# A change to a kernel

A Trainium2 kernel in Tile. Each change is traced through the code before it is run; then its result is given, and at the end why.

## The inputs

From the reference program:

~~~python
D_MODEL = 1024
BATCH = 1
SEQ = 1024
DEPTH = 1
HEAD_DIM = 64
N_Q_HEADS = 8
N_KV_HEADS = 2
WINDOW = 128
ATT_BLOCK = 128
N_BUCKETS = 32
MAX_DISTANCE = 128
REC_HEADS = 4
REC_KEY_DIM = 128
REC_VAL_DIM = 128
REC_CHUNK = 64
D_FF = 2816
PLE_DIM = 256
EPS = 1e-6
ATT_Q_W = N_Q_HEADS * HEAD_DIM
ATT_KV_W = N_KV_HEADS * HEAD_DIM
REC_K_W = REC_HEADS * REC_KEY_DIM
REC_V_W = REC_HEADS * REC_VAL_DIM
IN_W = ATT_Q_W + 2 * ATT_KV_W + 2 * REC_K_W + 2 * REC_V_W + 2 * D_MODEL
kernel_name = "hybrid_swa_hgrn2_macaron_block"
_drawn_inputs = setup_inputs
def setup_inputs(seed: int = 0) -> dict:
    key = jax.random.key(seed)
    ks = jax.random.split(key, 24)
    f32 = jnp.float32
    def nrm(k, shape, scale):
        return jax.random.normal(k, shape, f32) * scale
    def gain(k, shape):
        return 1.0 + 0.05 * jax.random.normal(k, shape, f32)
    return {
        "x": nrm(ks[0], (BATCH, SEQ, D_MODEL), 1.0),
        "p": nrm(ks[1], (DEPTH, BATCH, SEQ, PLE_DIM), 1.0),
        "rel_bias": nrm(ks[2], (N_BUCKETS, N_Q_HEADS), 0.5),
        "lb_param": nrm(ks[3], (DEPTH + 1, REC_K_W), 1.0),
        "norm_ffn1": gain(ks[4], (DEPTH, D_MODEL)),
        "w_ffn1_in": nrm(ks[5], (DEPTH, D_MODEL, 2 * D_FF), D_MODEL ** -0.5),
        "w_ffn1_out": nrm(ks[6], (DEPTH, D_FF, D_MODEL), D_FF ** -0.5),
        "norm_mix": gain(ks[7], (DEPTH, D_MODEL)),
        "w_in": nrm(ks[8], (DEPTH, D_MODEL, IN_W), D_MODEL ** -0.5),
        "attn_sinks": nrm(ks[9], (DEPTH, N_Q_HEADS), 1.0),
        "rec_norm": gain(ks[10], (DEPTH, REC_VAL_DIM)),
        "w_att_proj": nrm(ks[11], (DEPTH, ATT_Q_W, D_MODEL), ATT_Q_W ** -0.5),
        "w_rec_proj": nrm(ks[12], (DEPTH, REC_V_W, D_MODEL), REC_V_W ** -0.5),
        "w_out": nrm(ks[13], (DEPTH, D_MODEL, D_MODEL), D_MODEL ** -0.5),
        "norm_ffn2": gain(ks[14], (DEPTH, D_MODEL)),
        "w_ffn2_in": nrm(ks[15], (DEPTH, D_MODEL, 2 * D_FF), D_MODEL ** -0.5),
        "w_ffn2_out": nrm(ks[16], (DEPTH, D_FF, D_MODEL), D_FF ** -0.5),
        "norm_ple": gain(ks[17], (DEPTH, D_MODEL)),
        "w_ple_gate": nrm(ks[18], (DEPTH, D_MODEL, D_MODEL), D_MODEL ** -0.5),
        "w_ple_proj": nrm(ks[19], (DEPTH, PLE_DIM, D_MODEL), PLE_DIM ** -0.5),
        "norm_final": gain(ks[20], (D_MODEL,)),
    }
def setup_inputs(seed=0):
    import zlib
    import numpy as np
    out = dict(_drawn_inputs(seed))
    spreads = {}
    factors = {'norm_ffn1': 2.678,
     'attn_sinks': 8.0,
     'rec_norm': 3.9,
     'norm_ffn2': 3.284,
     'norm_ple': 54.312,
     'rel_bias': 3.733}
    for name, (base, spread) in spreads.items():
        noise = np.random.default_rng([zlib.crc32(name.encode()), seed]).standard_normal(out[name].shape)
        drawn = base * np.exp(spread * noise) if base else spread * noise
        out[name] = __import__('jax').numpy.asarray(drawn.astype(out[name].dtype))
    for name, factor in factors.items():
        out[name] = (out[name] * factor).astype(out[name].dtype)
    return out
~~~

## The kernel

This version passes the check below. Parts that the changes do not touch are left out, as marked.

~~~python
from contextlib import ExitStack
import concourse.bass as bass
import concourse.tile as tile
from concourse import bass_utils, mybir
from concourse._compat import with_exitstack
F32 = mybir.dt.float32
F32R = mybir.dt.float32r
I32 = mybir.dt.int32
AF = mybir.ActivationFunctionType
ALU = mybir.AluOpType
AX = mybir.AxisListType
P = 128
T = 1024
HB = 512
D = 1024
DC = D // P
DFF = 2816
FC = DFF // P
# ... lines 19 to 23 left out
NB = T // P
HALVES = (slice(0, HB), slice(HB, T))
R_FFN1, R_MIX, R_FFN2, R_PLE, R_FINAL, R_LB0, R_LB1, R_REC = 0, 8, 16, 24, 32, 40, 44, 48
N_ROWS = 49
class InOrder:
    def __init__(self, tc, engine):
        self.tc, self.engine = tc, engine
# ... lines 31 to 35 left out
class Engines:
    def __init__(self, tc):
        self.tensor, self.sync, self.gpsimd = tc.nc.tensor, tc.nc.sync, tc.nc.gpsimd
        self.scalar, self.vector = InOrder(tc, tc.nc.scalar), InOrder(tc, tc.nc.vector)
@with_exitstack
def kernel_body(ctx: ExitStack, tc: tile.TileContext, x, p, rel_bias, lb_param, norm_ffn1, w_ffn1_in,
                      w_ffn1_out, norm_mix, w_in, attn_sinks, rec_norm, w_att_proj, w_rec_proj, w_out,
                      norm_ffn2, w_ffn2_in, w_ffn2_out, norm_ple, w_ple_gate, w_ple_proj, norm_final,
                      c_ident, c_onehot, c_negrow, c_levels, out):
    nc = Engines(tc)
# ... lines 46 to 51 stand in the diff
    dram = ctx.enter_context(tc.tile_pool(name="dram", bufs=1, space=bass.MemoryType.DRAM))
    def blk(dt=F32, name="blk"):
        return blk_pool.tile([P, T], dt, name=name, tag="blk")
    def scr(name="scr"):
        return scr_pool.tile([P, HB], F32, name=name, tag="scr")
    def bank():
        return psum.tile([P, HB], F32, name="ps", tag="ps")
    def f32(t):
        return t.bitcast(F32)
    ident = const.tile([P, P], F32, name="ident")
    nc.sync.dma_start(ident, c_ident)
    levels = const.tile([P, 320], I32, name="levels")
    warm = const.tile([P, 1], F32, name="warm")
    nc.vector.memset(warm, 0.0)
    nc.scalar.activation(warm, warm, AF.Silu)
    def split(src, dt_hi, dt_lo, hi_eng=None, lo_eng=None):
# ... lines 68 to 73 stand in the diff
        return lambda raw: nc.sync.dma_start(raw.rearrange("p (k c) -> p k c", c=P), cols(*a, **kw))
    def load_aq(i):
        def load(raw):
            rv = raw.rearrange("p (k j c) -> p k j c", j=2, c=64)
            for j in range(2):
                nc.sync.dma_start(rv[:, :, j, :], cols(w_in[0], C_AQ + (4 * j + i) * 64, 64))
        return load
    def load_att_proj(c):
        def load(raw):
            for j in range(2):
                nc.sync.dma_start(
                    raw[64 * j:64 * j + 64, :].rearrange("p (k c) -> p k c", c=P),
                    w_att_proj[0, 256 * j:256 * j + 256, c * P:(c + 1) * P].rearrange("(k p) c -> p k c", p=64))
# ... lines 87 to 96 stand in the diff
    HEAD = (("ri", C_RI), ("rf", C_RF), ("rq", C_RQ), ("rg", C_RG))
    GATES = [f"g{n}{c}" for c in range(DC) for n in "ab"]
    MIX = ["av", "ak", "aq0", "aq1", *GATES[0:3], "aq2", *GATES[3:6], "aq3"]
    MIX += [f"{n}{hh}" for hh in range(4) for n, _ in HEAD] + GATES[6:]
    def plan_mix():
        c0 = {f"{n}{hh}": c + hh * P for hh in range(4) for n, c in HEAD}
        c0.update({f"g{n}{c}": (C_GA, C_GB)["ab".index(n)] + c * P for c in range(DC) for n in "ab"})
        c0.update({"av": C_AV, "ak": C_AK})
        for key in MIX:
            yield key, DC, load_aq(int(key[2])) if key[:2] == "aq" else load_cols(w_in[0], c0[key])
# ... lines 107 to 113 stand in the diff
            for c in range(DC):
# ... lines 115 to 152 stand in the diff
        return (wh, xs[k][0]), (wh, xs[k][1]), (wl, xs[k][0])
    side = []
    def side_step():
        if side:
            side[0][0] -= 1
            if side[0][0] == 0:
                side.pop(0)[1]()
    def gemm_steps(w, kc, xs, ps):
        for k in range(kc):
            for n, (wk, xk) in enumerate(passes(w, k, xs)):
                for b in range(2):
                    nc.tensor.matmul(ps[b], wk, xk[:, HALVES[b]], start=(k == 0 and n == 0),
# ... lines 165 to 170 stand in the diff
        for _ in gemm_steps(w, kc, xs, ps):
            pass
        return ps
    def sums(acc, nt=NB):
        v = small.tile([P, nt], F32, name="st_v", tag="st_v")
        for t0 in range(0, nt, 4):
            n = min(4, nt - t0)
            ps = bank()
            for t in range(n):
                nc.tensor.transpose(ps[:, t * P:(t + 1) * P], acc[:, (t0 + t) * P:(t0 + t + 1) * P], ident)
            nc.vector.tensor_reduce(v[:, t0:t0 + n], ps[:, 0:n * P].rearrange("p (t q) -> p t q", q=P), AX.X,
                                    ALU.add)
        return v
    def rsqrt_steps(v, n_feat, nt=NB):
        nc.vector.tensor_scalar(v, v, 1.0 / n_feat, EPS, ALU.mult, ALU.add)
        bits = small.tile([P, nt], I32, name="st_b", tag="st_b")
        nc.vector.tensor_scalar(bits, v.bitcast(I32), -0.5, 1597463007.0, ALU.mult, ALU.add)
        r = bits.bitcast(F32)
        nc.vector.tensor_scalar_mul(v, v, -0.5)
        for _ in range(3):
            yield
# ... lines 192 to 195 left out
            nc.vector.scalar_tensor_tensor(rn, r2, 1.5, r, ALU.add, ALU.mult)
            r = rn
        return r
    def rsqrt(v, n_feat, nt=NB):
        steps = rsqrt_steps(v, n_feat, nt)
        while True:
            try:
                next(steps)
            except StopIteration as e:
                return e.value
    def stats(acc, n_feat, nt=NB):
        return rsqrt(sums(acc, nt), n_feat, nt)
    def bcast(r, name):
        rb = blk(name=name)
        for b in range(2):
            ps = bank()
            for t in range(4):
                nc.tensor.transpose(ps[:, t * P:(t + 1) * P], r[:, 4 * b + t:4 * b + t + 1].to_broadcast([P, P]),
                                    ident)
            nc.scalar.copy(rb[:, HALVES[b]], ps)
        return rb
    R = {}
    def stats_later(acc, first_at=5, then=3):
        def first():
            R["r"] = stats(acc, D)
        def second():
            R["rstd"] = bcast(R["r"], "rstd")
        R.pop("rstd", None)
        side.extend([[first_at, first], [then, second]])
    def add_square(acc, h, c):
        if c == 0:
            nc.scalar.activation(acc, h, AF.Square)
        else:
            for b, sl in enumerate(HALVES):
                sq = scr("sq")
                nc.scalar.activation(sq, h[:, sl], AF.Square)
                (nc.vector if b and c == DC - 1 else nc.gpsimd).tensor_add(acc[:, sl], acc[:, sl], sq)
    def prep(h, gcol, name):
        hi = blk(F32R, name + "h")
        lo = blk(F32R, name + "l")
        for sl in HALVES:
            nc.scalar.activation(hi[:, sl], h[:, sl], AF.Copy, scale=gcol)
        for sl in HALVES:
            nc.vector.scalar_tensor_tensor(lo[:, sl], h[:, sl], gcol, f32(hi)[:, sl], ALU.mult, ALU.subtract)
# ... lines 240 to 256 stand in the diff
    nc.sync.dma_start(rows[R_LB0:R_LB0 + 8, :], lb_param.rearrange("l (c q) -> (l c) q", q=P))
    nc.sync.dma_start(rows[R_REC:R_REC + 1, :], rec_norm)
    nc.sync.dma_start(levels, c_levels)
    rel_t = const.tile([32, 8], F32, name="rel_t")
    nc.sync.dma_start(rel_t, rel_bias)
    onehot = blk(name="onehot")
    nc.sync.dma_start(onehot[0:32, 0:384], c_onehot)
    nc.sync.dma_start(onehot[0:8, 384:768], c_negrow)
    sinks = const.tile([P, 8], F32, name="sinks")
    nc.sync.dma_start(sinks, attn_sinks.to_broadcast([P, 8]))
    pcol = const.tile([P, N_ROWS], F32, name="pcol")
    def gain(r, c):
        return pcol[:, r + c:r + c + 1]
# ... lines 270 to 312 stand in the diff
        nc.vector.tensor_copy(pcol[:, DC:], ps[:, DC:N_ROWS])
    lb = const.tile([P, 4], F32, name="lb")
    lb1 = const.tile([P, 4], F32, name="lb1")
    reld = dram.tile([8, P * 384], F32, name="reld")
    def parameters():
        small_params()
        ps = bank()
        nc.tensor.matmul(ps[0:8, 0:384], rel_t, onehot[0:32, 0:384], start=True, stop=True)
        relrow = small.tile([8, 384], F32, name="relrow", bufs=1)
# ... lines 322 to 324 left out
        lbm = small.tile([P, 4], F32, name="lbm", bufs=1)
        nc.vector.tensor_max(lbm, pcol[:, R_LB0:R_LB0 + 4], pcol[:, R_LB1:R_LB1 + 4])
        lbe = small.tile([P, 2, 4], F32, name="lbe", bufs=1)
        for j, r in enumerate((R_LB0, R_LB1)):
            nc.vector.tensor_sub(lbe[:, j, :], pcol[:, r:r + 4], lbm)
        nc.scalar.activation(lbe, lbe, AF.Exp)
        lbs = small.tile([P, 4], F32, name="lbs", bufs=1)
        nc.vector.tensor_add(lbs, lbe[:, 0, :], lbe[:, 1, :])
# ... lines 333 to 400 stand in the diff
    def proj_task(key):
        w = weights(key)
        ps = [bank(), bank()]
        yield from gemm_steps(w, DC, xg, ps)
        deferred.append(lambda: projected(key, ps))
    def projected(key, ps):
        if key in GATES:
            j, c = "ab".index(key[1]), int(key[2:])
            for b, sl in enumerate(HALVES):
                o = scr("gl")
                nc.vector.tensor_mul(o, ps[b], R["rstd"][:, sl])
                nc.sync.dma_start(gspill[j, c, :, sl], o)
        elif key[:2] in ("aq", "ak"):
            o = [[blk(F32R, key) for _ in range(1 if key[1] == "q" else 2)] for _ in range(2)]
            for b, sl in enumerate(HALVES):
                t = scr("qk")
                nc.vector.tensor_mul(t, ps[b], R["rstd"][:, sl])
                for j in range(2):
                    (stack_q if key[1] == "q" else stack_k)(t, o[j], j, sl)
            tasks[key] = o
        else:
            o = blk(name=key)
            for b, sl in enumerate(HALVES):
                nc.vector.tensor_mul(o[:, sl], ps[b], R["rstd"][:, sl])
            tasks[key] = o
    def rows_of(j):
        return slice(64 * j, 64 * j + 64), slice(64 - 64 * j, 128 - 64 * j)
    def stack_q(t, o, j, sl):
        own, other = rows_of(j)
        nc.scalar.copy(o[0][own, sl], t[own, :])
        nc.vector.tensor_sub(o[0][other, sl], t[own, :], f32(o[0])[own, sl])
    def stack_k(t, o, j, sl):
        own, other = rows_of(j)
        nc.scalar.copy(o[0][own, sl], t[own, :])
        nc.scalar.copy(o[0][other, sl], t[own, :])
        nc.vector.tensor_sub(o[1][own, sl], t[own, :], f32(o[0])[own, sl])
        nc.vector.tensor_sub(o[1][other, sl], t[own, :], f32(o[0])[own, sl])
    def pump(n):
        while n and queue:
            try:
                next(queue[0])
                n -= 1
            except StopIteration:
                queue.pop(0)
    def need(name):
        while name not in tasks:
            if not queue:
                flush()
            pump(1)
        return tasks.pop(name)
    def to_tok(src, name):
# ... lines 452 to 462 left out
    for j in range(2):
        src = bass.AP(reld.tensor, reld.offset + j * 4 * P * 384 + 127, [[383, P], [P * 384, 4], [1, 256]])
# ... lines 465 to 470 left out
    def attention(i, u, q, dst):
# ... lines 472 to 474 left out
        for j in range(2):
# ... lines 476 to 486 left out
            if n0 == 0:
                nc.vector.memset(sv[:, j, 0, 0:P], NEG)
                nc.vector.scalar_tensor_tensor(sv[:, j, 0, P:], pv[:, 0, P:], ATT_SCALE, bj[:, P:],
                                               ALU.mult, ALU.add)
                nc.vector.scalar_tensor_tensor(sv[:, j, 1, :], pv[:, 1, :], ATT_SCALE, bj, ALU.mult, ALU.add)
            else:
                nc.vector.scalar_tensor_tensor(
                    sv[:, j], pv, ATT_SCALE, bj.rearrange("p (o k) -> p o k", o=1).to_broadcast([P, 2, 256]),
                    ALU.mult, ALU.add)
# ... lines 496 to 504 left out
        for j in range(2):
            for m in range(2):
                nc.scalar.activation(sv[:, j, m, :], sv[:, j, m, :], AF.Exp, bias=nm4[:, j, m:m + 1],
                                     accum_out=den[:, j, m:m + 1])
# ... lines 509 to 511 left out
        nc.vector.tensor_tensor(
            out=s.rearrange("p (a k) -> p a k", k=256), in0=s.rearrange("p (a k) -> p a k", k=256),
            in1=den.rearrange("p j (n o) -> p (j n) o", o=1).to_broadcast([P, 4, 256]), op=ALU.mult)
        yield
        sts = []
        for j in range(2):
            pt = bank()
            for a in range(4):
                if n0 == 0 and a == 0:
                    continue
                nc.tensor.transpose(pt[:, a * P:(a + 1) * P], s[:, (4 * j + a) * P:(4 * j + a + 1) * P], ident)
            a0 = P if n0 == 0 else 0
            st = scr("pT")
            nc.scalar.copy(st[:, a0:], pt[:, a0:])
            sts.append(st)
        yield
        po = bank()
        for j in range(2):
            st = sts[j]
            for m in range(2):
                n = n0 + m
                ks = [kb for kb in range(2) if n - 1 + kb >= 0]
                for kb in ks:
                    nc.tensor.matmul(po[64 * j:64 * j + 64, m * P:(m + 1) * P],
                                     av[:, (n - 1 + kb) * P + 64 * j:(n - 1 + kb) * P + 64 * j + 64],
# ... lines 537 to 547 stand in the diff
        if step < 16:
            i, u = divmod(step, 4)
            if u == 0:
                q = aq.pop(0) if i == 0 else need(f"aq{i}")
                o = blk(name="att")
                outs.append(o)
            units.append(attention(i, u, q, o))
            next(units[step])
            pump(2)
        if 1 <= step <= 16:
            next(units[step - 1])
            pump(2)
        if step >= 2:
            next(units[step - 2], None)
            pump(2)
    def hgrn(hh):
# ... lines 564 to 567 left out
        k = blk(name="rk")
        for sl in HALVES:
            nc.scalar.activation(f[:, sl], f[:, sl], AF.Sigmoid)
            nc.vector.tensor_scalar(f[:, sl], f[:, sl], lb1[:, hh:hh + 1], lb[:, hh:hh + 1], ALU.mult, ALU.add)
            nc.vector.tensor_scalar(k[:, sl], f[:, sl], -1.0, 1.0, ALU.mult, ALU.add)
        nc.scalar.activation(rg, rg, AF.Sigmoid)
        yield
        vtok = to_tok(vT, "ri")
        yield
        at = blk(name="at")
        for b in range(2):
            ps = bank()
            for t in range(4):
                cs = slice((4 * b + t) * P, (4 * b + t + 1) * P)
                nc.tensor.matmul(ps[:, t * P:(t + 1) * P], k[:, cs], q[:, cs], start=True, stop=True)
            nc.vector.tensor_tensor(
                out=at[:, HALVES[b]].rearrange("p (c t) -> p c t", t=P), in0=ps.rearrange("p (c t) -> p c t", t=P),
                in1=ident.rearrange("p (o t) -> p o t", o=1).to_broadcast([P, 4, P]), op=ALU.mult)
        def upper(x, b):
            return x.rearrange("p (n x b) -> p n x b", x=2, b=b)[:, :, 1, :]
        def fold(x, b, side, factor):
            n = T // b // 2
            v = x.rearrange("p (n x b) -> p n x b", x=2, b=b)[:, :, side, :]
            w = factor[:, 0:2 * n].rearrange("p (n x) -> p n x", x=2)[:, :, 1 - side:2 - side]
            (nc.gpsimd if side else nc.vector).tensor_tensor(out=v, in0=v, in1=w.to_broadcast([P, n, b]), op=ALU.mult)
        def double(factor, n):
            fn = decays[:, T - 2 * n:T - n]
            v = factor[:, 0:2 * n].rearrange("p (n x) -> p n x", x=2)
            nc.vector.tensor_tensor(out=fn.rearrange("p (n x) -> p n x", x=1), in0=v[:, :, 0:1],
                                    in1=v[:, :, 1:2], op=ALU.mult)
# ... lines 598 to 627 left out
        def two_levels(b):
            tiles = [blk(name="q48") for _ in range(2)]
            F[2 * b] = double(F[b], T // b // 2)
            def part(i, g):
                return tiles[i][:, 0:768].rearrange("p (s g u) -> p s g u", g=3, u=32)[:, :, g, :]
# ... lines 633 to 681 left out
        ps = bank()
# ... lines 683 to 690 left out
        qs, ks = q, k
# ... lines 692 to 708 left out
        for b in range(2):
            ps = bank()
            for t in range(4):
                c = 4 * b + t
                cs = slice(c * P, (c + 1) * P)
# ... lines 714 to 716 left out
            nc.scalar.copy(o[:, HALVES[b]], ps)
        sq = blk(name="rsq")
        nc.scalar.activation(sq, o, AF.Square)
        yield
        r = stats(sq, P)
        yield
        yield
        rr = bcast(r, "rrstd")
        nc.gpsimd.tensor_mul(rg, rg, rr)
        nc.vector.scalar_tensor_tensor(o, o, gain(R_REC, 0), rg, ALU.mult, ALU.mult)
        recs.append(o)
    recs = []
    for hh in range(4):
        for _ in hgrn(hh):
            pump(2)
    atts = [split_blk(a, "as") for a in outs]
    recs = [split_blk(a, "rs") for a in recs]
    while queue:
        pump(1)
    def load_gates(c):
        g = [blk(name="gate") for _ in range(2)]
# ... lines 738 to 740 left out
    flush()
    ms = []
    gts = [load_gates(0), load_gates(1)]
    def merge(pa, pb, g):
        mh, ml = blk(F32R, "mh"), blk(F32R, "ml")
# ... lines 746 to 748 left out
        for b, sl in enumerate(HALVES):
# ... lines 750 to 752 left out
        for b, sl in enumerate(HALVES):
            nc.scalar.copy(mh[:, sl], ga[:, sl])
        for b, sl in enumerate(HALVES):
            nc.vector.tensor_sub(ml[:, sl], ga[:, sl], f32(mh)[:, sl])
        ms.append((mh, ml))
    for c in range(DC):
        if c + 2 < DC:
            gts.append(load_gates(c + 2))
# ... lines 761 to 788 stand in the diff
        nc.sync.dma_start(prow[c].rearrange("p (t q) -> p t q", q=P),
                          p[0, 0, :, c * P:(c + 1) * P].rearrange("(t p) q -> p t q", p=P))
    wpraw = [blk(name="wpraw") for _ in range(2)]
    for k in range(2):
        nc.sync.dma_start(wpraw[k], w_ple_proj[0, k * P:(k + 1) * P, :])
    wps, pt, orow = [], [], {}
    def embed():
        for k in range(2):
            wps.append(split_blk(wpraw[k], "wp"))
        for j in range(2):
            ph, pl = blk(F32R, "ph"), blk(F32R, "pl")
            for b, sl in enumerate(HALVES):
                ps = bank()
                for t in range(4):
                    nc.tensor.transpose(ps[:, t * P:(t + 1) * P],
                                        prow[j][:, (4 * b + t) * P:(4 * b + t + 1) * P], ident)
                split(ps, ph[:, sl], pl[:, sl])
            pt.append((ph, pl))
    def product(w, kc, xs, sl):
        ps = bank()[:, 0:sl.stop - sl.start]
        for k in range(kc):
            for n, (wk, xk) in enumerate(passes(w, k, xs)):
                nc.tensor.matmul(ps, wk, xk[:, sl], start=(k == 0 and n == 0), stop=(k == kc - 1 and n == 2))
            side_step()
        return ps
    def turn(c, t0, n, hg):
        ps = bank()
        for t in range(n):
            nc.tensor.transpose(ps[:, t * P:(t + 1) * P], hg[:, t * P:(t + 1) * P], ident)
        for t in range(n):
            (nc.scalar.copy if t % 2 else nc.vector.tensor_copy)(
                orow[t0 + t][c // 4][:, c % 4 * P:(c % 4 + 1) * P], ps[:, t * P:(t + 1) * P])
    def final(t0, n, acc):
        v = sums(acc, n)
        yield
        r = yield from rsqrt_steps(v, D, n)
        for t in range(n):
            yield
            o = orow.pop(t0 + t)
            nc.scalar.activation(o[0], o[0], AF.Copy, scale=r[:, t:t + 1])
            nc.vector.tensor_scalar_mul(o[1], o[1], r[:, t:t + 1])
            for b, sl in enumerate(HALVES):
                nc.sync.dma_start(out[0, (t0 + t) * P:(t0 + t + 1) * P, sl], o[b])
    class Unit:
        def __init__(self, c, t0, n, acc, key, fetch):
            self.c, self.t0, self.n, self.acc, self.key, self.fetch = c, t0, n, acc, key, fetch
            self.sl, self.width = slice(t0 * P, (t0 + n) * P), n * P
        def gate(self):
            if self.key not in ws:
                ws[self.key] = weights(self.key)
            self.pg = product(ws[self.key], DC, xg, self.sl)
        def proj(self):
            c = self.c
            self.pp = bank()[:, 0:self.width]
            for k in range(2):
                for i, (j, m) in enumerate(((0, 0), (0, 1), (1, 0))):
                    nc.tensor.matmul(self.pp, wps[k][j][:, c * P:(c + 1) * P], pt[k][m][:, self.sl],
                                     start=(k + i == 0), stop=(k + i == 3))
        def add(self, meanwhile=lambda: None):
            c, acc = self.c, self.acc
            h = hT[c][:, self.sl]
            g = scr("g")[:, 0:self.width]
            nc.vector.tensor_mul(g, self.pg, R["rstd"][:, self.sl])
# ... lines 852 to 856 left out
            self.hg = scr("hg")[:, 0:self.width]
            sq = acc if c == 0 else scr("sq")[:, 0:self.width]
            nc.scalar.activation(sq, h, AF.Square)
            if c == DC - 1:
                nc.vector.tensor_scalar_mul(self.hg, h, gain(R_FINAL, c))
            else:
                nc.scalar.activation(self.hg, h, AF.Copy, scale=gain(R_FINAL, c))
            meanwhile()
            if c == DC - 1:
                nc.vector.tensor_add(acc, acc, sq)
            elif c:
                nc.gpsimd.tensor_add(acc, acc, sq)
        def end(self):
            if self.c == 0:
                for t in range(self.n):
                    if self.t0:
                        orow[self.t0 + t] = [hT[2 * (self.t0 - 4 + t) + b][:, 0:HB] for b in range(2)]
                    else:
                        o = blk(name="orow")
                        orow[t] = [o[:, sl] for sl in HALVES]
            turn(self.c, self.t0, self.n, self.hg)
            if self.c == DC - 1:
                finals.append(final(self.t0, self.n, self.acc))
# ... lines 880 to 886 stand in the diff
        us.append(Unit(c, 4 + 2 * g, 2, fa[1][:, 2 * g * P:(2 * g + 2) * P], keys[DC + c],
                       keys[DC + c + 1] if g == 0 and c < DC - 1 else None))
    finals = []
    def finish(wait=False):
        for f in finals:
            for _ in f:
                if not wait:
                    break
    for i, u in enumerate(us[:-1]):
        u.gate()
# ... lines 897 to 904 left out
        if u.fetch:
            ws[u.fetch] = weights(u.fetch)
    us[-2].proj()
    us[-2].add()
    side.append([4, lambda: (us[-3].end(), finish(), finish())])
    us[-1].gate()
# ... lines 911 to 919 left out
def _constants():
    import numpy as np
    ident = np.eye(P, dtype=np.float32)
# ... lines 923 to 925 left out
    bucket = np.where(n < 16, n, np.minimum(large, 31))
    valid = (dist >= 0) & (dist < 128)
    onehot = ((np.arange(32)[:, None] == bucket[None, :]) & valid[None, :]).astype(np.float32)
    negrow = np.broadcast_to(np.where(valid, 0.0, NEG).astype(np.float32), (8, 384))
    s = np.arange(P)[:, None]
    lev = []
    def mask(width, b, low):
        u = np.arange(width).reshape(-1, 2, b)[:, 1, :].reshape(-1)[None, :]
        lev.append(((s % width) // (2 * b) == u // (2 * b)) & low)
# ... lines 935 to 942 left out
def kernel(**inputs):
# ... lines 944 to 950 left out
    for name, a in [(n, inputs[n]) for n in _INS] + _constants():
        a = _np.ascontiguousarray(a)
        arrays[f"in_{name}_dram"] = a
        args.append(nc.dram_tensor(f"in_{name}_dram", a.shape, _mybir.dt.from_np(a.dtype),
                                   kind="ExternalInput").ap())
    args.append(nc.dram_tensor("out_0_dram", (1, T, D), F32, kind="ExternalOutput").ap())
# ... lines 957 to 960 left out
~~~

## The check

Each version is built for the chip and then run in the instruction-level simulator with its race detector on. The run must end, and the outputs must be finite and agree with the reference within bounds. A version can fail by a data race, a semaphore race, a deadlock, NaN or inf, wrong values, a read of memory that it has not written, or a refusal by the build. The simulator fills memory that was never written with NaN and refuses most reads of bytes that still belong to an earlier tile. Tile gives a tile its slot at its first write; tiles of one tag take their slots in the order in which the code first writes them, while other ready work may be reordered; a deadlock over slots is found when the kernel is built.

## Change 1, to the kernel above

~~~diff
--- before.py
+++ after.py
@@ -46,6 +46,7 @@
     const = ctx.enter_context(tc.tile_pool(name="const", bufs=1))
     blk_pool = ctx.enter_context(tc.tile_pool(name="blk", bufs=38))
     stage = ctx.enter_context(tc.tile_pool(name="stage", bufs=3))
+    wpool = ctx.enter_context(tc.tile_pool(name="wpool", bufs=7))
     scr_pool = ctx.enter_context(tc.tile_pool(name="scr", bufs=5))
     small = ctx.enter_context(tc.tile_pool(name="small", bufs=3))
     psum = ctx.enter_context(tc.tile_pool(name="psum", bufs=8, space=bass.MemoryType.PSUM))
@@ -68,6 +69,7 @@
         (hi_eng or nc.scalar.copy)(dt_hi, src)
         (lo_eng or nc.vector).tensor_sub(dt_lo, src, f32(dt_hi))
     GROUPS = (6, 6, 5, 5)
+    PAIRED = (0, 4, 1, 5, 2, 6, 3, 7)
     def cols(w, c, n=P, k0=0, kc=DC):
         return w[k0 * P:(k0 + kc) * P, c:c + n].rearrange("(k p) c -> p k c", p=P)
     def load_cols(*a, **kw):
@@ -87,10 +89,10 @@
         return load
     def plan_ffn(n, w_up, w_down):
         f0 = 0
+        for f in range(FC):
+            yield f"gate{n}.{f}", DC, load_cols(w_up, f * P)
+            yield f"up{n}.{f}", DC, load_cols(w_up, DFF + f * P)
         for gn in GROUPS:
-            for f in range(f0, f0 + gn):
-                yield f"gate{n}.{f}", DC, load_cols(w_up, f * P)
-                yield f"up{n}.{f}", DC, load_cols(w_up, DFF + f * P)
             for c in range(DC):
                 yield f"down{n}.{f0}.{c}", gn, load_cols(w_down, c * P, P, f0, gn)
             f0 += gn
@@ -107,7 +109,7 @@
         for c in range(DC):
             yield f"pa{c}", 4, load_att_proj(c)
             yield f"pb{c}", 4, load_cols(w_rec_proj[0], c * P, P, 0, 4)
-        for c in range(DC):
+        for c in PAIRED:
             yield f"out{c}", DC, load_cols(w_out[0], c * P)
     def plan_ple():
         for r in range(2):
@@ -115,38 +117,80 @@
                 yield f"ple{r}.{c}", DC, load_cols(w_ple_gate[0], c * P)
     plan = [*plan_ffn(1, w_ffn1_in[0], w_ffn1_out[0]), *plan_mix(), *plan_ffn(2, w_ffn2_in[0], w_ffn2_out[0]),
             *plan_ple()]
-    raws, ready = [], []
-    def load_next():
-        i = len(raws)
-        if i < len(plan):
+    raws, items, where = [], [], {}
+    for r, (key, _, _) in enumerate(plan):
+        if key[:2] != "up":
+            where[key] = len(items)
+            items.append((r, key[:4] == "gate"))
+    prepared = [{} for _ in items]
+    done = [0, 0]
+    def load_to(r):
+        while len(raws) < min(r, len(plan)):
+            i = len(raws)
             raw = stage.tile([P, plan[i][1] * P], F32, name="wraw", tag="wraw")
             plan[i][2](raw)
             raws.append(raw)
-    def split_next():
-        i = len(ready)
-        if i < len(plan):
-            n = plan[i][1] * P
-            hi = stage.tile([P, n], F32R, name="whi", tag="whi")
-            lo = stage.tile([P, n], F32R, name="wlo", tag="wlo")
-            split(raws[i], hi, lo, lo_eng=nc.gpsimd if plan[i][0][:3] == "ple" else None)
-            raws[i] = None
-            ready.append((hi, lo))
-    taken = []
+    def parts(src, n, lo_eng=None):
+        hi = wpool.tile([P, n], F32R, name="whi", tag="w")
+        lo = wpool.tile([P, n], F32R, name="wlo", tag="w")
+        split(src, hi, lo, lo_eng=lo_eng)
+        return [(hi[:, i:i + HB], lo[:, i:i + HB]) for i in range(0, n, HB)] if n == T else (hi, lo)
+    def columns_step(i, r):
+        load_to(r + 3)
+        n = plan[r][1] * P
+        hi = wpool.tile([P, n], F32R, name="whi", tag="w")
+        lo = wpool.tile([P, n], F32R, name="wlo", tag="w")
+        split(raws[r], hi, lo, lo_eng=nc.gpsimd if plan[r][0][:3] == "ple" else None)
+        raws[r] = None
+        prepared[i]["w"] = hi, lo
+    def halves_step(i, r, step):
+        w = prepared[i]
+        if step == 1:
+            load_to(r + 3)
+            w["A11"], w["A12"] = parts(raws[r], T)
+        elif step == 2:
+            s = blk(name="wsum")
+            w["s"] = s
+            nc.vector.tensor_add(s[:, 0:HB], raws[r + 1][:, 0:HB], raws[r + 1][:, HB:T])
+            nc.vector.tensor_sub(s[:, HB:T], s[:, 0:HB], raws[r][:, 0:HB])
+            w["S1"], w["S2"] = parts(s, T)
+        elif step == 3:
+            s = blk(name="wsum")
+            nc.vector.tensor_sub(s[:, 0:HB], raws[r][:, 0:HB], raws[r + 1][:, 0:HB])
+            nc.vector.tensor_sub(s[:, HB:T], raws[r][:, HB:T], w.pop("s")[:, HB:T])
+            w["S3"], w["S4"] = parts(s, T)
+            raws[r] = None
+            load_to(r + 4)
+        else:
+            t = wpool.tile([P, T], F32R, name="whl", tag="w")
+            split(raws[r + 1][:, HB:T], t[:, 0:HB], t[:, HB:T])
+            w["A22"] = t[:, 0:HB], t[:, HB:T]
+            raws[r + 1] = None
+            load_to(r + 5)
+    def ensure(i, step=1):
+        while done < [min(i, len(items) - 1), step] and done[0] < len(items):
+            k, n = done
+            r, halves = items[k]
+            if n == (4 if halves else 1):
+                if k == len(items) - 1:
+                    return
+                done[:] = [k + 1, 0]
+                continue
+            if halves:
+                halves_step(k, r, n + 1)
+            else:
+                columns_step(k, r)
+            done[1] = n + 1
     deferred = []
     def flush():
         while deferred:
             deferred.pop(0)()
     def weights(key):
-        i = len(taken)
-        assert plan[i][0] == key, (plan[i][0], key)
-        taken.append(key)
-        while len(raws) < min(i + 3, len(plan)):
-            load_next()
-        while len(ready) < min(i + 2, len(plan)):
-            split_next()
-        w, ready[i] = ready[i], None
+        i = where[key]
+        ensure(i)
+        ensure(i + 1)
         flush()
-        return w
+        return prepared[i].pop("w")
     def passes(w, k, xs):
         wh = w[0][:, k * P:(k + 1) * P]
         wl = w[1][:, k * P:(k + 1) * P]
@@ -165,6 +209,88 @@
                                      stop=(k == kc - 1 and n == 2))
             side_step()
             yield
+    def product7(key, right, post, before={}):
+        i = where[key]
+        w = prepared[i]
+        def step(n):
+            for f in before.get(n, ()):
+                f()
+        def prod(ps, left, rt, first=True):
+            wh, wl = w.pop(left)
+            for k in range(4):
+                xh, xl = right[k][rt]
+                ks = slice(k * P, (k + 1) * P)
+                for n, (a, b) in enumerate(((wh, xh), (wh, xl), (wl, xh))):
+                    nc.tensor.matmul(ps, a[:, ks], b, start=first and k + n == 0, stop=k == 3 and n == 2,
+                                     skip_group_check=not first)
+                side_step()
+        ensure(i, 2)
+        step(1)
+        a = bank()
+        prod(a, "A11", "B11")
+        flush()
+        ensure(i, 3)
+        step(2)
+        b = bank()
+        prod(b, "S2", "T2")
+        p1 = scr("p1")
+        nc.scalar.copy(p1, a)
+        step(3)
+        e = bank()
+        prod(e, "S1", "T1")
+        u2 = scr("u2")
+        nc.vector.tensor_add(u2, b, p1)
+        ensure(i, 4)
+        step(4)
+        prod(a, "A12", "B21", first=False)
+        u4 = scr("u4")
+        nc.vector.tensor_add(u4, e, u2)
+        ensure(i + 1, 1)
+        step(5)
+        g = bank()
+        prod(g, "S3", "T3")
+        post.c11(a)
+        step(6)
+        f = bank()
+        prod(f, "S4", "B22")
+        post.c22(g, u4)
+        ensure(i + 1, 2)
+        step(7)
+        prod(g, "A22", "T4", first=False)
+        post.c12(f, u4)
+        deferred.append(lambda: post.c21(g, u2))
+    class Halves:
+        def __init__(self, be, bo):
+            self.be, self.bo, self.t = be, bo, {}
+        def parts(self, src, a, b):
+            hi, lo = blk(F32R, "xh"), blk(F32R, "xl")
+            split(src, hi, lo)
+            self.t[a], self.t[b] = [(hi[:, sl], lo[:, sl]) for sl in HALVES]
+        def raw(self):
+            t = blk(F32R, "xhl")
+            split(self.be[:, 0:HB], t[:, 0:HB], t[:, HB:T])
+            self.t["B11"] = t[:, 0:HB], t[:, HB:T]
+        def sums(self, eng):
+            be, bo = self.be, self.bo
+            self.t13, self.t24 = t13, t24 = blk(name="xsum"), blk(name="xsum")
+            eng.tensor_sub(t13[:, 0:HB], be[:, HB:T], be[:, 0:HB])
+            eng.tensor_sub(t13[:, HB:T], bo[:, HB:T], be[:, HB:T])
+            eng.tensor_add(t24[:, 0:HB], t13[:, HB:T], be[:, 0:HB])
+            eng.tensor_sub(t24[:, HB:T], bo[:, 0:HB], t24[:, 0:HB])
+        def p24(self):
+            self.parts(self.t24, "T2", "T4")
+        def p13(self):
+            self.parts(self.t13, "T1", "T3")
+        def odd(self):
+            self.parts(self.bo, "B21", "B22")
+        def all(self, eng):
+            self.raw()
+            self.sums(eng)
+            self.p24()
+            self.p13()
+            self.odd()
+        def __getitem__(self, n):
+            return self.t[n]
     def gemm(key, kc, xs):
         w = weights(key)
         ps = [bank(), bank()]
@@ -240,17 +366,13 @@
         return hi, lo
     rows = const.tile([64, P], F32, name="rows")
     nc.sync.dma_start(rows[R_FFN1:R_FFN1 + DC, :], norm_ffn1.rearrange("o (c q) -> (o c) q", q=P))
-    def load_x(c):
-        r = blk(name="xcol")
-        for b in range(2):
-            nc.sync.dma_start(r[:, HALVES[b]].rearrange("p (t q) -> p t q", q=P),
-                              x[0, HALVES[b], c * P:(c + 1) * P].rearrange("(t p) q -> p t q", p=P))
-        return r
-    xcol = []
-    for c in range(DC):
-        xcol.append(load_x(c))
-        if c < 2:
-            load_next()
+    xrow = []
+    for t in range(NB):
+        r = blk(name="xrow")
+        nc.sync.dma_start(r, x[0, t * P:(t + 1) * P, :])
+        xrow.append(r)
+        if t == 3:
+            load_to(2)
     for r0, src in ((R_MIX, norm_mix), (R_FFN2, norm_ffn2), (R_PLE, norm_ple)):
         nc.sync.dma_start(rows[r0:r0 + DC, :], src.rearrange("o (c q) -> (o c) q", q=P))
     nc.sync.dma_start(rows[R_FINAL:R_FINAL + DC, :], norm_final.rearrange("(c q) -> c q", q=P))
@@ -270,43 +392,41 @@
     ps = bank()
     nc.tensor.transpose(ps[:, 0:DC], rows[0:DC, :], ident[0:DC, 0:DC])
     nc.vector.tensor_copy(pcol[:, 0:DC], ps[:, 0:DC])
-    hT = []
-    acc = blk(name="acc")
-    xg = []
+    hspill = dram.tile([DC, P, T], F32, name="hspill")
+    aspill = dram.tile([2, FC, P, T], F32, name="aspill")
+    xv = const.tile([P, NB], F32, name="xv")
+    xe = []
     def take_x(c):
         h = blk(name="hT")
-        hi = blk(F32R, "xgh")
-        lo = blk(F32R, "xgl")
-        ps = [bank(), bank()]
-        for b in range(2):
+        b_ = blk(name="xe")
+        for b, sl in enumerate(HALVES):
+            ps = bank()
             for t in range(4):
-                nc.tensor.transpose(ps[b][:, t * P:(t + 1) * P],
-                                    xcol[c][:, (4 * b + t) * P:(4 * b + t + 1) * P], ident)
-        for b, sl in enumerate(HALVES):
-            nc.scalar.activation(hi[:, sl], ps[b], AF.Copy, scale=gain(R_FFN1, c))
-        for b, sl in enumerate(HALVES):
-            nc.vector.scalar_tensor_tensor(lo[:, sl], ps[b], gain(R_FFN1, c), f32(hi)[:, sl], ALU.mult, ALU.subtract)
-        hT.append(h)
-        xg.append((hi, lo))
-        return c, h, ps
-    def keep_x(c, h, ps):
-        sq = [acc[:, sl] if c == 0 else scr("sq") for sl in HALVES]
-        for b, sl in enumerate(HALVES):
-            nc.vector.tensor_copy(h[:, sl], ps[b])
-            nc.scalar.activation(sq[b], ps[b], AF.Square)
-            if c:
-                nc.gpsimd.tensor_add(acc[:, sl], acc[:, sl], sq[b])
-    kept = []
-    for c in range(2):
-        kept.append(take_x(c))
-        split_next()
-    for a in kept:
-        keep_x(*a)
-    def first_acc():
-        R["r"] = stats(acc, D)
+                nc.tensor.transpose(ps[:, t * P:(t + 1) * P], xrow[4 * b + t][:, c * P:(c + 1) * P], ident)
+            nc.scalar.copy(h[:, sl], ps)
+            nc.vector.tensor_scalar_mul(b_[:, sl], h[:, sl], gain(R_FFN1, c))
+        nc.sync.dma_start(hspill[c], h)
+        return b_
+    ensure(0, 1)
+    xt = []
+    for j in range(4):
+        xt.append(Halves(take_x(j), take_x(j + 4)))
+        xt[j].raw()
+        xt[j].sums(nc.gpsimd)
+    ensure(0, 2)
+    for j in range(4):
+        xt[j].p24()
+    def squares():
+        for t in range(NB):
+            sq = blk(name="sq")
+            nc.scalar.activation(sq, xrow[t], AF.Square, accum_out=xv[:, t:t + 1])
     def first_rstd():
-        R["rstd"] = bcast(R["r"], "rstd")
-    side.extend([[20, first_acc], [3, first_rstd]])
+        R["rstd"] = bcast(rsqrt(xv, D), "rstd")
+    first_before = {
+        2: [lambda j=j: xt[j].p13() for j in range(4)],
+        3: [lambda j=j: xt[j].odd() for j in range(4)] + [squares],
+        5: [first_rstd],
+    }
     def small_params():
         ps = bank()
         nc.tensor.transpose(ps[:, 0:N_ROWS], rows[0:N_ROWS, :], ident[0:N_ROWS, 0:N_ROWS])
@@ -333,68 +453,84 @@
         nc.vector.reciprocal(lbs, lbs)
         nc.vector.tensor_mul(lb, lbe[:, 0, :], lbs)
         nc.vector.tensor_scalar(lb1, lb, -1.0, 1.0, ALU.mult, ALU.add)
-    side.append([30, parameters])
-    def activate(waiting, gs):
-        while waiting:
-            pg, pu = waiting.pop(0)
-            gh, gl = blk(F32R, "gh"), blk(F32R, "gl")
-            a, u = [scr("a"), scr("a")], [scr("u"), scr("u")]
-            for b, sl in enumerate(HALVES):
-                nc.vector.tensor_mul(a[b], pg[b], R["rstd"][:, sl])
-                nc.scalar.activation(a[b], a[b], AF.Silu)
-            for b, sl in enumerate(HALVES):
-                nc.vector.tensor_mul(u[b], pu[b], R["rstd"][:, sl])
-                nc.gpsimd.tensor_mul(a[b], a[b], u[b])
-            for b, sl in enumerate(HALVES):
-                nc.scalar.copy(gh[:, sl], a[b])
-            for b, sl in enumerate(HALVES):
-                nc.vector.tensor_sub(gl[:, sl], a[b], f32(gh)[:, sl])
-            gs.append((gh, gl))
-    def swiglu(n, hT, xg, next_row, after):
+    side.append([40, parameters])
+    class Gated:
+        def __init__(self, n, f):
+            self.n, self.f = n, f
+            self.g, self.u = blk(name="a"), blk(name="u")
+        def silu(self, sl):
+            nc.scalar.activation(self.g[:, sl], self.g[:, sl], AF.Silu)
+        def c11(self, a):
+            sl = HALVES[0]
+            nc.vector.tensor_mul(self.g[:, sl], a, R["rstd"][:, sl])
+            self.silu(sl)
+        def c22(self, g, u4):
+            nc.vector.tensor_add(self.u[:, HALVES[1]], g, u4)
+        def c12(self, f, u4):
+            sl = HALVES[1]
+            nc.vector.tensor_add(self.g[:, sl], f, u4)
+            nc.vector.tensor_mul(self.g[:, sl], self.g[:, sl], R["rstd"][:, sl])
+            self.silu(sl)
+        def c21(self, g, u2):
+            nc.vector.tensor_add(self.u[:, HALVES[0]], g, u2)
+            nc.gpsimd.tensor_mul(self.u, self.u, R["rstd"])
+            nc.gpsimd.tensor_mul(self.g, self.g, self.u)
+            nc.sync.dma_start(aspill[self.n - 1, self.f], self.g)
+    def swiglu(n, xt, next_row, after, before):
+        araw, gs = {}, {}
+        def fetch(f):
+            araw[f] = blk(name="araw")
+            nc.sync.dma_start(araw[f], aspill[n - 1, f])
+        def part(f):
+            gs[f] = split_blk(araw.pop(f), "g")
+        last = {3: [lambda: fetch(0), lambda: fetch(1)], 6: [lambda: part(0), lambda: fetch(2), lambda: fetch(3)],
+                7: [lambda: part(1), lambda: fetch(4)]}
+        for f in range(FC):
+            product7(f"gate{n}.{f}", xt, Gated(n, f), before if f == 0 else last if f == FC - 1 else {})
+        hT = []
+        nxt = []
+        for f in (2, 3, 4):
+            part(f)
+        fetch(5)
+        part(5)
+        for c in range(DC):
+            h = blk(name="hT")
+            nc.sync.dma_start(h, hspill[c])
+            hT.append(h)
         f0 = 0
-        nxt = []
-        acc = None
         for gi, gn in enumerate(GROUPS):
-            gs, waiting = [], []
-            for f in range(f0, f0 + gn):
-                start = not taken
-                if start:
-                    wg, wu = ready
-                    taken.extend(p[0] for p in plan[0:2])
-                    pg, pu = [bank(), bank()], [bank(), bank()]
-                    steps = gemm_steps(wg, DC, xg, pg), gemm_steps(wu, DC, xg, pu)
-                    for c in range(DC):
-                        for st in steps:
-                            next(st)
-                        if c + 2 < DC:
-                            keep_x(*take_x(c + 2))
-                    while len(raws) < 4:
-                        load_next()
-                    split_next()
-                else:
-                    pg = gemm(f"gate{n}.{f}", DC, xg)
-                    pu = gemm(f"up{n}.{f}", DC, xg)
-                waiting.append((pg, pu))
-                if "rstd" in R:
-                    deferred.append(lambda w=waiting, g=gs: activate(w, g))
-            def down(c, ps, last=gi == len(GROUPS) - 1):
+            final = gi == len(GROUPS) - 1
+            def down(c, ps, final=final):
                 for b, sl in enumerate(HALVES):
                     nc.vector.scalar_tensor_tensor(hT[c][:, sl], ps[b], 0.5, hT[c][:, sl], ALU.mult, ALU.add)
-                if last:
+                if final:
                     nxt.append(prep(hT[c], gain(next_row, c), "xg"))
                     add_square(acc, hT[c], c)
-                    after(c)
-            if gi == len(GROUPS) - 1:
-                acc = blk(name="acc")
+                    after(c, hT[c])
+            if final:
+                acc = blk(name="acc%d" % n)
+            f1 = f0 + gn
             for c in range(DC):
-                ps = gemm(f"down{n}.{f0}.{c}", gn, gs)
+                if not final and c == 0:
+                    fetch(f1)
+                ps = gemm(f"down{n}.{f0}.{c}", gn, [gs[f] for f in range(f0, f1)])
                 deferred.append(lambda c=c, ps=ps: down(c, ps))
-            f0 += gn
-        return nxt, acc
-    hspill = dram.tile([DC, P, T], F32, name="hspill")
-    def spill(c):
-        nc.sync.dma_start(hspill[c], hT[c])
-    xg, acc = swiglu(1, hT, xg, R_MIX, spill)
+                if not final and c < GROUPS[gi + 1]:
+                    if c + 1 < GROUPS[gi + 1]:
+                        fetch(f1 + c + 1)
+                    part(f1 + c)
+            for f in range(f0, f1):
+                del gs[f]
+            f0 = f1
+        return hT, nxt, acc
+    def split_blk(src, name):
+        hi, lo = blk(F32R, name + "h"), blk(F32R, name + "l")
+        for sl in HALVES:
+            split(src[:, sl], hi[:, sl], lo[:, sl])
+        return hi, lo
+    def spill(c, h):
+        nc.sync.dma_start(hspill[c], h)
+    _, xg, acc = swiglu(1, xt, R_MIX, spill, first_before)
     stats_later(acc)
     tasks = {}
     queue = []
@@ -537,11 +673,6 @@
                                      st[:, (2 * m + kb) * P:(2 * m + kb + 1) * P],
                                      start=(kb == ks[0]), stop=(kb == 1))
         nc.scalar.copy(dst[:, n0 * P:(n0 + 2) * P], po[:, 0:2 * P])
-    def split_blk(src, name):
-        hi, lo = blk(F32R, name + "h"), blk(F32R, name + "l")
-        for sl in HALVES:
-            split(src[:, sl], hi[:, sl], lo[:, sl])
-        return hi, lo
     units = []
     outs = []
     for step in range(16 + 2):
@@ -761,28 +892,33 @@
         pa = gemm(f"pa{c}", 4, atts)
         pb = gemm(f"pb{c}", 4, recs)
         deferred.append(lambda a=(pa, pb, gts[c]): merge(*a))
-    acc = blk(name="acc")
-    xg = []
+    acc = blk(name="accm")
+    xe, xt = {}, {}
     def residual(c, h, ps):
         for b, sl in enumerate(HALVES):
             nc.vector.tensor_add(h[:, sl], ps[b], h[:, sl])
-        xg.append(prep(h, gain(R_FFN2, c), "xg"))
-        add_square(acc, h, c)
+        e = xe[c] = blk(name="xe")
+        nc.scalar.activation(e, h, AF.Copy, scale=gain(R_FFN2, c))
+        add_square(acc, h, PAIRED.index(c))
         nc.sync.dma_start(hspill[c], h)
-    for c in range(DC):
+        if c >= 4:
+            j = c - 4
+            xt[j] = Halves(xe.pop(j), xe.pop(c))
+            if j < 1:
+                xt[j].all(nc.vector)
+            else:
+                xt[j].raw()
+    for c in PAIRED:
         h = blk(name="hT")
         nc.sync.dma_start(h, hspill[c])
         ps = gemm(f"out{c}", DC, ms)
         deferred.append(lambda a=(c, h, ps): residual(*a))
-    stats_later(acc)
-    hT = []
-    def reload():
-        for c in range(DC):
-            h = blk(name="hT")
-            nc.sync.dma_start(h, hspill[c])
-            hT.append(h)
-    side.append([8, reload])
-    xg, acc = swiglu(2, hT, xg, R_PLE, lambda c: None)
+    flush()
+    side.extend([[1, lambda: R.update(r=stats(acc, D))], [4, lambda: R.update(rstd=bcast(R["r"], "rstd"))]])
+    hT, xg, acc = swiglu(2, xt, R_PLE, lambda c, h: None, {
+        1: [lambda j=j: (xt[j].sums(nc.vector), xt[j].p24()) for j in range(1, 4)],
+        2: [lambda j=j: xt[j].p13() for j in range(1, 4)],
+        3: [lambda j=j: xt[j].odd() for j in range(1, 4)]})
     stats_later(acc, 9, 6)
     prow = [blk(name="prow") for _ in range(2)]
     for c in range(2):
@@ -880,7 +1016,8 @@
     ws = {}
     us = []
     keys = [f"ple{r}.{c}" for r in range(2) for c in range(DC)]
-    fa = [scr_pool.tile([P, HB], F32, name="facc", tag="facc", bufs=2) for _ in range(2)]
+    facc = blk(name="facc")
+    fa = [facc[:, sl] for sl in HALVES]
     for c in range(DC):
         us.append(Unit(c, 0, 4, fa[0], keys[c], keys[c + 1]))
     for c, g in [(c, g) for c in range(DC - 2) for g in range(2)] + [(6, 0), (7, 0), (6, 1), (7, 1)]:
~~~

### Trace

**1. The hunks.**
- New SBUF pool `wpool`, bufs=7, tag `w`.
- `PAIRED` order (0,4,1,5,...).
- `plan_ffn`: all gate/up loads first, then the down groups; `out{c}` in `PAIRED` order.
- `load_next`/`split_next` become `load_to`, `parts`, `columns_step`, `halves_step`, `ensure`. Tags `whi`, `wlo` leave `stage`; `wraw` (3 slots) stays.
- `product7`: seven products over banks a, b, e, g, f and scr tiles p1, u2, u4; `Halves` builds operands in `blk`.
- x loaded as 8 `xrow` tiles.
- `take_x` spills h; `aspill` in DRAM; `xv` filled by `accum_out`.
- `Gated` and `swiglu` spill and refetch activations; `split_blk` moves up.
- `residual` builds `Halves` for FFN2.
- `facc` moves from `scr_pool` to `blk`.

**2. SBUF.** Per partition, `whi` and `wlo` give back 2×3×4 KiB = 24 KiB and `facc` 2×2 KiB = 4 KiB. `wpool` takes 7×4 KiB = 28 KiB. `levels` and the other const tiles stay; `xv` adds 32 bytes. Growth is negligible.

**3. Algebra.** Left operands: A11, A12 are the gate weight's k-chunks 0–3 and 4–7, A21, A22 those of up. S1=A21+A22, S2=S1−A11, S3=A11−A21, S4=A12−S2. Right operands: rows be/bo, columns token halves. T1=B12−B11, T3=B22−B12, T2=T3+B11, T4=B21−T2.
- c11 = A11B11+A12B21.
- u2 = P1+S2T2, u4 = u2+S1T1.
- c12 = u4+S4B22.
- c22 = S3T3+u4.
- c21 = S3T3+A22(B21−T2)+u2.

This is Winograd's form; the sign of T4 is flipped so that it adds. rstd is per token column and multiplies both gate and up once. The values agree.

**4. Reopened groups.** `prod(a, "A12", "B21", first=False)` follows the read `nc.scalar.copy(p1, a)`. The Trainium skill, "PSUM — Partial Sum Buffer", states that the last flag has no effect, that the bits stay set until another first matmul covers the bank, and that a synchronised read mid-group is allowed. Tile a is still live, so it owns its bank. The same holds for g after c22. Live banks reach about six of eight, counting bcast.

**5. Weight slots.** `ensure(i, n)` runs steps up to n. Live `w` tiles in program order, item i:
- On entry: A (2) and S12 (2). After `ensure(i,3)`: 6.
- `ensure(i,4)`: S12 has been consumed, A22 joins: 5.
- `ensure(i+1,1)`: A_i is consumed; S34, A22 and the new A: 5.
- `ensure(i+1,2)`: A22, A, S12: 5.

The peak is 6 of 7. On `wraw`, step 1 of item r calls `load_to(r+3)`: r, r+1, r+2 fill the three slots. `load_to(r+4)` follows the last read of raw r, `load_to(r+5)` that of raw r+1. For the last gate, `ensure(i+1,2)` meets a column item with n==1, sets done to [i+2,0] and stops. `weights` then finds "w" prepared. No cycle here.

**6. scr slots (5).** p1, u2, u4 of item i are allocated; u2 lives until the deferred c21, flushed after the next A11 product. At most three or four are live.

**7. blk slots at the start (38).** Before `take_x`: 8 `xrow` and `onehot` = 9. `xrow` is read by `squares`, placed at step(3); `onehot` by `parameters`, 40 side steps later. Each j keeps be, bo, xhl, t13, t24 (5); h dies after its spill.
- After the j loop: 9+20 = 29. `wsum` of `ensure(0,2)`: 30.
- p24 four times, +2 −1 each: 34, with a transient 35.
- `ensure(0,3)`: the second `wsum` comes, both die: 33.
- p13: be died after `sums`, so the running count is 4 too high. Corrected: 25 after the loop, 29 before p13.
- p13: +1 each gives 33; odd: +1 each gives 37, and the last call needs both new tiles while bo is live: 36+2 = 38.
- `squares` takes slot 38 for `sq`; each trip then frees an `xrow`.

The peak is exactly 38, which fits. `Gated` tiles are first written later, in c11 and c22. `xv` is written by `squares` at step 3 and read at step 5; rstd exists before c11.

**8. Last FFN1 product.** Operands hold 7×4 = 28, rstd 1, `onehot` is gone. At f=21, `g`,`u` of f=20 die after the deferred c21 and its spill, which sits before step 3.
- Step 3: `xhl` tiles have been read for the last time (−4): 25; fetches give 27.
- c11 writes g (28); step 6: the T13 tiles are done (−8): 20. The rest fits.
- After the loop the operands are dead; gs 12, hT 8. In the final group: hT 8, gs 10, acc, nxt 16, rstd at most 1: 36.
- Third group: gs 10 + next 10 + araw 2 + hT 8 = 30. First group: 12+12+2+8 = 34. All fit.

`fetch(f)` reads `aspill` long after its write; f=21 is spilled at the flush inside the first down `weights`, and fetched in group three.

**9. FFN2 entry.** `ms` holds 16 tiles until `out7`'s matmuls end. Residuals run one trip late. Before `out7`: acc 1, j=0 holds 7, j=1 and j=2 hold xe, xe, xhl (6), xe3 pending. The h of c=7 is loaded before the flush of residual(3), with h3 live. Count at that flush: 16+1+7+6+h3+h7+xe3 = 33. At j=0's `all`: 16+1+be+bo+h4+h1 = 21 plus at most 8. The old rstd died with the mixer projections. After `ms` dies: 1+7+9 = 17, growing to 28 plus rstd. What the left-out lines 738–752 hold at this point is not visible.

Side steps: `stats` runs at side step 1, bcast four later, at step 5, inside the second product, well before c11. `R["rstd"]` is not popped but is overwritten before `c11` reads it. `add_square(acc, h, PAIRED.index(c))` initialises on c=0.

**10. hspill ordering.** FFN1 reloads `hspill[c]` written by `take_x`, then `spill` overwrites it after `down`, which depends on that load. FFN2 reloads what `residual` wrote. These are pool tiles, ordered by Tile.

**11. PLE phase.** hT 8, xg 16, acc, rstd, prow 2, wpraw 2, facc, wps 4, ph/pl 4, orow 4: the naive sum is 43. But acc dies in `stats`, prow and wpraw die in `embed`, leaving 8+16+1+4+4+4 = 37 and facc makes 38. Inside `embed` orow is not yet written. The call site of `embed` is left out. Exactly 38 fits; `fa[0]` is first written by the Square at c==0 before any add.

**12. Operand legality.** GpSimd `sums` and the `Gated` multiplies touch SBUF only. Each vector add takes at most one PSUM input, as the Trainium skill's PSUM page requires. Splits write F32R tiles by the existing `split`. `t[:, HB:T]` is written from `t[:, 0:HB]`, disjoint columns.

**13. Weighing.** No certain fault was found. The riskiest points are the two `blk` peaks of exactly 38, where one uncounted tile would deadlock, and the accumulation reopened on banks a and g with `start=first and k + n == 0` on tiles that still own their banks. The Winograd sums add rounding. The forecast is a pass, with a slot deadlock as the main alternative.

Verdict before the run: it passes the check (chance of passing: 66 in 100).

### Result

The version read memory that it had not written, or went out of bounds.

~~~text
RuntimeError: Attempt to read data for sbuf tensor acc1_4573 (id: 600) accessed memory that's potentially conflicting with
  - gh_3655 (line 55, id: 509)
~~~

## Trying a fix

The read was for `acc1`, FFN1's square accumulator; its slot still carried the bytes of an older `gh`, id 509, so nothing had written `acc1` there. In `swiglu` the deferred lambda binds `c` and `ps`, but looks `down` up when it runs. The product with c=7 of the third group is flushed by `weights` inside the fourth group's first gemm, after `def down` has been executed again with `final=True`. That call runs `add_square(acc, hT[7], 7)`, which adds into `acc` before c=0 initialises it, and it also puts a ninth pair first in `nxt`. Before the change, each group's gate and up gemms flushed ahead of the new `def down`; moving them out set this off. The repair binds each group's own `down`. The other printed deferred lambdas hold no name rebound before their flush.

~~~diff
--- before.py
+++ after.py
@@ -515,5 +515,5 @@
                     fetch(f1)
                 ps = gemm(f"down{n}.{f0}.{c}", gn, [gs[f] for f in range(f0, f1)])
-                deferred.append(lambda c=c, ps=ps: down(c, ps))
+                deferred.append(lambda c=c, ps=ps, down=down: down(c, ps))
                 if not final and c < GROUPS[gi + 1]:
                     if c + 1 < GROUPS[gi + 1]:
~~~

The carried-over call now keeps `final=False`, so `acc1` is first written whole by the Square of c=0, and `nxt` holds eight pairs in order; FFN2 is cured by the same line. The patch adds no tile and removes a premature pair and spill, so `blk` pressure falls from a version that already built. What remains is a hidden second fault in the reopened banks, rounding of the seven products, or left-out lines; the algebra recounts correctly, so a pass is likely. Chance of passing: 86 in 100.

The patched version passed the check.

The run confirms the late lookup of `down`: one bound default and the check passes, though the patched version was not run on a chip. The patch cures the fault and gives up no overlap and no part of the change. The same edited line serves FFN1 and FFN2. The cause's sentence on "other printed deferred lambdas" is a reading of the code; the run tests them only together with the rest.

## Why change 1 failed

The rule is Python's, and it decides the case from the code alone: a lambda's default is fixed when the lambda is made, while a free name is looked up when it runs, here at the `flush()` in the next `weights` call.

The same lambda stands in the passing kernel, where the next group's gate and up `gemm` calls flushed it before `down` was redefined.

A chip would be harmed too (not run). The later Square overwrites `acc`, but the first of the nine entries in `nxt` comes from an unfinished `hT[7]`, so `xg[k]` is shifted by one chunk against the weights.

The trace in hindsight. No step ran the down loop across a group boundary. Step 8 visited it for slots: "In the final group: hT 8, gs 10, acc, nxt 16". That assumed `down` runs its `final` branch eight times and that c==0 writes `acc` first. Step 9 noted "Residuals run one trip late" for `residual`, but the trace did not ask the same of `down`.

In the failing version `nxt` receives nine pairs, 18 tiles, so step 8's own sum becomes 38, not 36. Step 13's "No certain fault was found" passed over this one, and its forecast of a pass is false. The peak of 6 of 7 in step 5 and that of 38 in step 7 hold on recount. The slot deadlock named as the alternative did not occur; apart from the premature pair, the patched version keeps the same `blk` allocations.

To carry over. When a change removes the calls that flushed a deferred list between loop trips, follow the last closure of each trip to the point where it now runs. Check which free names (functions, tiles) have been rebound by then, and who first writes each tile that it reads.
